# A change to a kernel

A Trainium2 kernel in raw Bass. Each change is traced through the code before it is run; then its result is given, and at the end why.

## The inputs

From the reference program:

~~~python
D_MODEL = 1024
BATCH = 1
SEQ = 128
DEPTH = 2
DEC_BATCH = 1
DEC_SEQ = 256
PAST_LEN = 128
GRID_W = 64
N_EVEN = (DEPTH + 1) // 2
N_ODD = DEPTH // 2
CHUNK = 128
Q_BLOCK = 128
RET_HEADS = 4
RET_DK = 128
RET_DV = 128
ML_HEADS = 4
ML_DK = 128
ML_DV = 128
GQA_HEADS = 8
GQA_KV_HEADS = 2
GQA_HD = 64
DIFF_HEADS = 4
DIFF_DH = 64
ROPE_THETA = 10000.0
PEER_HEADS = 8
N_KEYS = 128
N_EXPERTS = N_KEYS * N_KEYS
PK_DIM = 256
PK_TOPK = 16
PEER_BLOCK = 128
N_MOD = 6
ALPHA = (2 * DEPTH) ** 0.25
BETA = (8 * DEPTH) ** -0.25
LN_EPS = 1e-5
RMS_EPS = 1e-6
EVEN_WIDTHS = (RET_HEADS * RET_DK, RET_HEADS * RET_DK, RET_HEADS * RET_DV, RET_HEADS * RET_DV,
               ML_HEADS * ML_DK, ML_HEADS * ML_DK, ML_HEADS * ML_DV, ML_HEADS * ML_DV, 4 * ML_HEADS)
EVEN_IN = sum(EVEN_WIDTHS)
EVEN_MIX = RET_HEADS * RET_DV + ML_HEADS * ML_DV
ODD_IN = sum(ODD_WIDTHS)
ODD_MIX = GQA_HEADS * GQA_HD + DIFF_HEADS * 2 * DIFF_DH
~~~

The reference program's inputs, by name, type and shape:

~~~text
x_prompt: float32 [1, 128, 1024]
x_sample: float32 [1, 256, 1024]
state_ret: float32 [1, 1, 2, 4, 128, 128]
state_mlstm_C: float32 [1, 1, 2, 4, 128, 128]
state_mlstm_n: float32 [1, 1, 2, 4, 128]
state_mlstm_m: float32 [1, 1, 2, 4]
cache_gqa_k: float32 [1, 1, 128, 2, 64]
cache_gqa_v: float32 [1, 1, 128, 2, 64]
cache_diff_k: float32 [1, 1, 128, 4, 2, 64]
cache_diff_v: float32 [1, 1, 128, 4, 128]
c: float32 [1, 1024]
c_ctx: float32 [1024]
ada_w: float32 [2, 1024, 6144]
ada_b: float32 [2, 6144]
ln_g: float32 [2, 2, 1024]
ln_b: float32 [2, 2, 1024]
even_w_in: float32 [1, 1024, 4112]
even_b_gate: float32 [1, 16]
ret_decay_logit: float32 [1, 2, 4]
ret_gn_g: float32 [1, 512]
ml_gn_g: float32 [1, 512]
even_w_out: float32 [1, 1024, 1024]
odd_w_in: float32 [1, 1024, 2304]
q_norm_g: float32 [1, 64]
k_norm_g: float32 [1, 64]
diff_lambda: float32 [1, 4, 64]
diff_subln_g: float32 [1, 128]
odd_w_out: float32 [1, 1024, 1024]
peer_w_q: float32 [2, 1024, 2048]
peer_sub_keys: float32 [2, 2, 128, 128]
peer_u: float32 [2, 16384, 1024]
peer_v: float32 [2, 16384, 1024]
~~~

## The kernel

This version passes the check below. Parts that the changes do not touch are left out, as marked.

~~~python
from contextlib import ExitStack
import math
import numpy as np
import concourse.bass as bass
from concourse import mybir
from concourse.alu_op_type import AluOpType as ALU
F32 = mybir.dt.float32
F32R = mybir.dt.float32r
BF16 = mybir.dt.bfloat16
F16 = mybir.dt.float16
U32 = mybir.dt.uint32
ACT = mybir.ActivationFunctionType
AX = mybir.AxisListType.X
P = 128
D = 1024
KB = D // P
TT = 3
T = TT * P
DEPTH = 2
N_MOD = 6
H = 4
HW = H * P
# ... lines 23 to 27 left out
CH = 512
EVEN_CH = 256
JC = 4
ADA_CH = N_MOD * D // CH
# ... lines 32 to 40 left out
C_IDENT, C_IOTA, C_KEEPF, C_KEEPB, C_RELF, C_RELB = (P * n for n in range(6))
# ... lines 42 to 46 left out
class Steps:
    def __init__(self, eng, sem):
        self.eng, self.sem, self.n = eng, sem, 0
    def mark(self, ins):
        self.n += 1
        ins.then_inc(self.sem, 1)
    def wait(self):
        self.eng.wait_ge(self.sem, self.n)
# ... lines 55 to 57 left out
def build(nc, I, O):
# ... lines 59 to 65 left out
    def unique(name):
        names[name] = names.get(name, 0) + 1
        return f"{name}_{names[name]}"
    def sb(st, name, shape, dt=F32):
        return st.enter_context(nc.sbuf_tensor(unique(name), shape, dt))
    def ps(st, name, shape, dt=F32):
        return st.enter_context(nc.psum_tensor(unique(name), shape, dt))
    def sem(st, name):
        s = nc.alloc_semaphore(unique(name))
        taken_sems.append(s)
        return s
    with top:
        X = sb(top, "X", [P, TT, D])
        CST = sb(top, "CST", [P, C_ALL])
        MOD = sb(top, "MOD", [P, DEPTH, N_MOD * KB, 2])
        CT = sb(top, "cond_t", [P, KB, 2])
        B = sb(top, "ada_b_t", [P, DEPTH * N_MOD * KB])
# ... lines 83 to 85 left out
        ROOM = -(-nc.sbuf_base // 32) * 32
        WD = nc.dram_tensor("spread_gates", [P, T // TG, N_KEYS, TG], F32).ap()
        ident = CST[:, C_IDENT:C_IDENT + P]
        iota = CST[:, C_IOTA:C_IOTA + P]
        FIRST = 2 * ADA_CH // N_MOD * 2
        HALF_COLS = CH // 2
# ... lines 92 to 97 stand in the diff
                    mm = pe.matmul(PR[32 * i:32 * i + 2, m % 2, 0:HALF_COLS], CT[:, 4 * kk + i, :], AW[:, 4 * kk + i, :],
                                   start=(kk == 0), stop=(kk == 1))
            mm.then_inc(used, 1)
        def mod_columns(pe, PM, ROW, PICK, m, turned):
            for c in range(2):
                at = (m * 2 + c) * 2
                mm = pe.matmul(PM[:, at:at + 2], ROW[:, m % 2, c * P:(c + 1) * P], PICK[:, 0:2], start=True, stop=True)
            mm.then_inc(turned, 1)
        def mod_add(dve, v, l, PM, a, b):
            c = slice(a * KB, b * KB)
            v.seq(dve.tensor_tensor(MOD[:, l, c, :], PM[:, 2 * a * KB:2 * b * KB].rearrange("p (c j) -> p c j", j=2),
                                    B[:, (l * N_MOD + a) * KB:(l * N_MOD + b) * KB].unsqueeze(2).broadcast_to([P, (b - a) * KB, 2]), ALU.add))
            for part in (1, 4):
                if a <= part < b:
                    m = MOD[:, l, part * KB:(part + 1) * KB, :]
                    v.seq(dve.tensor_scalar_add(m, m, 1.0))
        def modulation():
            with ExitStack() as st:
                SLOTS = 4
                W = sb(st, "ada_w_ring", [P, SLOTS, KB, HALF_COLS])
                E = sb(st, "cond_e", [P, KB, 2])
                ROW = sb(st, "mod_rows", [P, 2, HALF_COLS])
                PICK = sb(st, "mod_pick", [P, 32])
                LNR = sb(st, "ln_in_rows", [2 * DEPTH * 2 * KB, P])
                PR = ps(st, "mod_row_ps", [P, 2, CH])
                PM = ps(st, "mod_ps", [P, N_MOD * KB * 2])
                PL = ps(st, "ln_ps", [P, 2 * DEPTH * 2 * KB])
                ln_in, ln_turned = sem(st, "ln_in"), sem(st, "ln_turned")
                w_in = [sem(st, f"ada_w_in{s}") for s in range(SLOTS)]
                small_in, rest_in, w_used, e_done, v_step, cond_ready, row_ready, turned, rows_zero, pick_made = (
                    sem(st, n) for n in ("small_in", "rest_in", "ada_w_used", "exp_done", "v_step", "cond_ready", "row_ready", "turned",
# ... lines 129 to 131 left out
                def _(sp):
                    sp.dma_start(CT[:, :, :], I["cond_t"]).then_inc(small_in, 16)
                    for m in range(FIRST):
                        if m >= SLOTS:
                            sp.wait_ge(w_used, m - SLOTS + 1)
                        sp.dma_start(W[:, m % SLOTS], ada_half(0, m)).then_inc(w_in[m % SLOTS], 16)
                @block.scalar
                def _(act):
                    act.wait_ge(small_in, 16)
                    act.activation(E[:, :, :], CT[:, :, :], ACT.Exp, scale=-1.0).then_inc(e_done, 1)
# ... lines 142 to 148 left out
                    for m in range(FIRST):
# ... lines 150 to 152 left out
                        act.activation(ROW[:, m % 2, :], PR[:, m % 2, 0:HALF_COLS], ACT.Copy).then_inc(row_ready, 1)
                @block.tensor
                def _(pe):
                    pe.wait_ge(cond_ready, 1)
                    pe.wait_ge(rows_zero, 2)
                    for m in range(FIRST):
                        pe.wait_ge(w_in[m % SLOTS], 16 * (m // SLOTS + 1))
                        if m >= 2:
                            pe.wait_ge(row_ready, m - 1)
                        mod_half(pe, PR, W[:, m % SLOTS], m, w_used)
                        if m:
                            if m == 1:
                                pe.wait_ge(pick_made, 1)
                            pe.wait_ge(row_ready, m)
                            mod_columns(pe, PM, ROW, PICK, m - 1, turned)
                    pe.wait_ge(row_ready, FIRST)
# ... lines 169 to 172 left out
                def _(dve):
                    v = Steps(dve, v_step)
                    for n in range(2):
                        dve.memset(PR[:, n, :], 0.0).then_inc(rows_zero, 1)
# ... lines 177 to 179 left out
                    dve.tensor_tensor(CT[:, :, :], CT[:, :, :], E[:, :, :], ALU.mult).then_inc(cond_ready, 1)
                    dve.wait_ge(rest_in, 16 * (2 + TT))
                    dve.tensor_reduce(PICK[:, :], ident.rearrange("p (j c) -> p c j", j=4), AX, ALU.add).then_inc(pick_made, 1)
# ... lines 183 to 186 left out
        def load_ahead(sp, loads):
            for to, source, landed in loads:
                sp.dma_start(to, source).then_inc(landed, 16)
        def transpose_modulate(HT, l, first, split=None, ahead=(), COLS=None, gate=True):
            with ExitStack() as st:
# ... lines 192 to 195 left out
                turned, act_took, dve_took, gate_done, cols, gate_took = (
                    sem(st, n) for n in ("turned", "act_took", "dve_took", "gate_done", "gate_cols_ready", "gate_took"))
                lo_done = sem(st, "lo_done")
# ... lines 199 to 226 left out
                def _(act):
                    for kb in range(0, KB, 2):
# ... lines 229 to 231 left out
                        act.activation(HT[:, kb, P:T], PT[:, kb % 4, P:T], ACT.Identity, scale=mod(first + 1, kb, 1),
                                       bias=mod(first, kb, 1)).then_inc(act_took, 1)
                    if gate:
                        act.wait_ge(gate_done, 1)
                    for c in range(2 if gate else 0):
                        act.activation(GATE[:, c, :], PG[:, c].rearrange("p a n -> p (a n)"), ACT.Copy).then_inc(gate_took, 1)
                @block.vector
                def _(dve):
                    for kb in range(1, KB, 2):
# ... lines 241 to 243 left out
                        dve.tensor_scalar(HT[:, kb, P:T], PT[:, kb % 4, P:T], mod(first + 1, kb, 1), mod(first, kb, 1),
                                          ALU.mult, ALU.add).then_inc(dve_took, 1)
# ... lines 246 to 254 left out
        def even_project(HT, HH, HL, W, w_in, QKT, RV, RG, MVA, MO, LI, FF, RT):
            DT, QD, KD, CD = RT
            with ExitStack() as st:
                SLOTS, PARTS, NCH = len(w_in), 2, 8 * HW // EVEN_CH
                HALVES = HW // EVEN_CH
# ... lines 260 to 270 left out
                AW = sb(st, "ada_w_ring", [P, 2, KB, HALF_COLS])
                ROW = sb(st, "mod_rows", [P, 2, HALF_COLS])
                PICK = sb(st, "mod_pick", [P, 32])
                COLS = sb(st, "gate_cols", [P, KB, 2, P])
                PR = ps(st, "mod_row_ps", [P, 2, CH])
                PM = ps(st, "mod_ps", [P, N_MOD * KB * 2])
# ... lines 277 to 279 left out
                aw_in = [sem(st, f"ada_w_in{n}") for n in range(2)]
                aw_used, row_ready, turned, rows_zero, pick_made, gate_mod, cols_made, gate_rows, gate_taken = (
                    sem(st, n) for n in ("ada_w_used", "row_ready", "turned", "rows_zero", "pick_made", "gate_mod", "gate_cols_made",
                                         "gate_rows", "gate_taken"))
# ... lines 284 to 312 left out
                def _(pe):
                    for n in range(NCH):
# ... lines 315 to 329 left out
                        pe.wait_ge(aw_in[n % 2], 16 * (n // 2 + 1))
                        if n == 0:
                            pe.wait_ge(rows_zero, 2)
                            pe.wait_ge(pick_made, 1)
                        if n >= 2:
                            pe.wait_ge(row_ready, n - 1)
                        mod_half(pe, PR, AW[:, n % 2], FIRST + n, aw_used)
                        if n:
                            pe.wait_ge(row_ready, n)
# ... lines 339 to 349 left out
                    pe.wait_ge(row_ready, NCH)
# ... lines 351 to 357 left out
                def _(act):
                    def high_part(n):
# ... lines 360 to 362 left out
                        act.activation(WH[:, n % PARTS], W[:, n % SLOTS], ACT.Copy).then_inc(w_hi, 1)
# ... lines 364 to 380 left out
                    for n in range(NCH):
                        if 2 <= n + 1 < NCH:
                            high_part(n + 1)
                        for i in range(items(n + 1) - items(n)):
# ... lines 385 to 394 left out
                            if what == 0:
                                act.activation(RV[:, t, heads, :], src.rearrange("p (h e) -> p h e", h=PER), ACT.Copy).then_inc(item_taken, 1)
                            elif what == 1:
                                g = half * TT + t
                                act.activation(RG[:, t, at], src, ACT.Copy).then_inc(rg_in, 1)
# ... lines 400 to 402 left out
                            elif what == 2:
                                act.activation(MVA[:, t, heads, 0:P], src.rearrange("p (h e) -> p h e", h=PER), ACT.Copy).then_inc(item_taken, 1)
                            else:
                                act.activation(MO[:, t, at], src, ACT.Sigmoid).then_inc(item_taken, 1)
                        act.wait_ge(aw_used, n + 1)
                        if n >= 2:
                            act.wait_ge(turned, n - 1)
                        act.activation(ROW[:, n % 2, :], PR[:, (FIRST + n) % 2, 0:HALF_COLS], ACT.Copy).then_inc(row_ready, 1)
                        if GATE_AT <= n < GATE_AT + 4:
                            c, half = divmod(n - GATE_AT, 2)
                            act.wait_ge(gate_rows, n - GATE_AT + 1)
                            act.activation(GATE[:, c, half * CH:(half + 1) * CH], PG[:, :], ACT.Copy).then_inc(gate_taken, 1)
# ... lines 415 to 419 left out
                def _(dve):
# ... lines 421 to 426 left out
                    for n in range(2):
                        dve.memset(PR[:, n, :], 0.0).then_inc(rows_zero, 1)
                    dve.tensor_reduce(PICK[:, :], ident.rearrange("p (j c) -> p c j", j=4), AX, ALU.add).then_inc(pick_made, 1)
# ... lines 430 to 440 left out
                    for n in range(NCH):
                        if 2 <= n + 1 < NCH:
                            low_part(n + 1)
                        what, half = divmod(n - NT, HALVES)
# ... lines 445 to 450 left out
                        if n == 5:
                            dve.wait_ge(turned, 4)
                            mod_add(dve, v, 0, PM, 2, 3)
                            dve.sem_inc(gate_mod, 1)
# ... lines 455 to 461 stand in the diff
                SU = sb(st, "state1", [P, 2, H, P])
                NS = sb(st, "prompt_state", [P, 2, H, P])
# ... lines 464 to 466 left out
                PA = ps(st, "att_ps", [P, 2, CH])
                PK = ps(st, "k_rows_ps", [P, 2, CH])
                PS = ps(st, "state_ps", [P, 2, CH])
                PO = ps(st, "out_ps", [P, 2, CH])
                s_in, att_done, att_t, k_done, k_rows, st_done, st_taken, o_done, o_taken, q_dec, out_st = (
                    sem(st, n) for n in ("state_in", "att_done", "att_t_ready", "k_turned", "k_rows_ready", "state_done",
                                         "state_taken", "o_done", "o_taken", "q_decayed_ready", "state_out"))
                block = st.enter_context(nc.Block())
                KINDS = ((0, 0), (0, 1), (1, 0), (2, 1))
# ... lines 476 to 481 stand in the diff
                @block.tensor
                def _(pe):
                    def begin(h):
# ... lines 485 to 487 left out
                        for t in range(TT):
                            mm = pe.matmul(PA[:, h % 2, t * P:(t + 1) * P], QKT[:, H + h, t * P:(t + 1) * P],
                                           QKT[:, h, t * P:(t + 1) * P], start=True, stop=True)
                        mm.then_inc(att_done, 1)
                        for t in range(TT):
                            mm = pe.transpose(PK[:, h % 2, t * P:(t + 1) * P], QKT[:, H + h, t * P:(t + 1) * P], ident)
# ... lines 494 to 518 left out
                def _(act):
                    def rows(h):
                        act.wait_ge(k_done, h + 1)
                        if h >= 2:
                            act.wait_ge(st_done, h - 1)
                        for n, (t, d) in enumerate(KINDS):
                            ins = act.activation(KR[:, h % 2, n, :], PK[:, h % 2, t * P:(t + 1) * P], ACT.Copy,
                                                 scale=KD[:, d * H + h:d * H + h + 1])
                        ins.then_inc(k_rows, 1)
                    rows(0)
                    rows(1)
                    for h in range(H):
                        act.wait_ge(o_done, h + 1)
                        act.activation(MIX[:, :, h, :], PO[:, h % 2, 0:T].rearrange("p (t e) -> p t e", t=TT),
                                       ACT.Copy).then_inc(o_taken, 1)
# ... lines 534 to 611 left out
        def restore_x(pool, LN, row_in, step, done):
            pool.wait_ge(row_in, 32)
            for t in range(TT):
                pool.tensor_tensor(X[:, t, :], X[:, t, :], LN[:, 0, :], ALU.mult).then_inc(step, 1)
                pool.wait_ge(step, t + 1)
                pool.tensor_tensor(X[:, t, :], X[:, t, :], LN[:, 1, :], ALU.add).then_inc(done, 1)
# ... lines 618 to 620 left out
        def out_project(MIX, MT, W, w_in, l, HH, HL, ahead, behind, RG=None):
            with ExitStack() as st:
# ... lines 623 to 630 left out
                normed, x_turned, x_taken, scaled = (sem(st, n) for n in ("normed", "x_turned", "x_taken", "scaled"))
# ... lines 632 to 738 left out
        def peer_front(l, M, shared, ada):
            (HH, HL, U, UH, UL, HG, V0, W0, PH_, HD, u_in, uh, ul, h_done, g_done, v0_in, w0_in, WQ, KEY, wq_in, key_in) = shared
            with ExitStack() as st:
# ... lines 742 to 788 left out
                if ada is not None:
                    PIECES, HALVES, SLOTS = 4 * ADA_CH, 2 * ADA_CH, 4
                    AW = M.at("ada_w_ring", M.v0, [P, SLOTS, 4, 256])
                    ROW, PICK = take["mod_rows"], take["mod_pick"]
                    PR = ps(early, "mod_row_ps", [P, 2, CH])
                    PM = ps(early, "mod_ps", [P, N_MOD * KB * 2])
                    aw_in = [sem(st, f"ada_w_in{n}") for n in range(SLOTS)]
                    aw_used, row_done, row_ready, mod_turned, rows_zero, pick_made, mod_made = (sem(st, n) for n in (
# ... lines 797 to 803 left out
                def ada_piece(m):
                    half, kg = divmod(m, 2)
                    n, hf = divmod(half, 2)
                    return I["ada_w"][ada * ADA_CH + n][:, 4 * kg:4 * kg + 4, 256 * hf:256 * hf + 256]
# ... lines 808 to 1226 left out
        def peer_experts(l, M, shared, out, behind, next_h):
            (HH, HL, U, UH, UL, HG, V0, W0, PH_, HD, u_in, uh, ul, h_done, g_done, v0_in, w0_in, WQ, KEY, wq_in, key_in) = shared
            with ExitStack() as st:
# ... lines 1230 to 1331 left out
                def _(act):
                    def high_part(n):
                        if n % JC == 0:
                            act.wait_ge(u_in[n // JC % 2], 16 * (n // (2 * JC) + 1))
                        act.activation(UH[:, n % 2, :], U[n // JC % 2][:, n % JC, :], ACT.Copy).then_inc(uh, 1)
                    def v_part(o):
# ... lines 1338 to 1342 left out
                        act.activation(hi, V[o // JC % 2][:, o % JC, :], ACT.Copy).then_inc(vh, 1)
# ... lines 1344 to 1366 left out
                def _(pool):
                    if out is not None:
                        pool.wait_ge(row_in, 32)
                        for t in range(TT - 1):
# ... lines 1371 to 1374 left out
                            pool.tensor_tensor(x, x, LN[:, 1, :], ALU.add).then_inc(x_ready, 1)
                        pool.wait_ge(x_ready, TT - 1)
                @block.vector
                def _(dve):
# ... lines 1379 to 1421 left out
                    if out is not None:
                        x, t = X[:, TT - 1, :], TT - 1
                        dve.wait_ge(row_in, 32)
                        for half in range(2):
                            c = slice(half * CH, (half + 1) * CH)
                            v.seq(dve.scalar_tensor_tensor(x[:, c], x[:, c], S[2][:, t, 0:1], LN[:, 0, c], ALU.subtract, ALU.mult))
                            dve.scalar_tensor_tensor(x[:, c], x[:, c], S[2][:, t, 2:3], LN[:, 1, c], ALU.mult, ALU.add).then_inc(x_last, 1)
                        dve.wait_ge(x_last, 2)
        def peer_buffers(l):
            M = Map(ROOM, nc.sbuf_usable_end - ROOM)
# ... lines 1432 to 1440 left out
            u_in = [sem(st, f"u_in{n}") for n in range(2)]
            wq_in = [sem(st, f"peer_w_in{n}") for n in range(2)]
            key_in = sem(st, "key_in")
# ... lines 1444 to 1447 left out
        def peer(l, buffers, out=None, behind=(), next_h=None):
            with ExitStack() as st:
# ... lines 1450 to 1455 left out
                HD = nc.dram_tensor(unique("hidden_early"), [P, EARLY // 4, 4, T], F32).ap()
                uh, ul, h_done, g_done, v0_in, w0_in = (sem(st, n) for n in (
# ... lines 1458 to 1464 stand in the diff
                SLOTS, PARTS, NW = len(w_in), 2, W[0].shape[-1]
                NCH = Z.shape[-1] // NW
# ... lines 1467 to 1473 left out
                PJ = ps(st, "proj_ps", [P, 4, CH])
                PG = ps(st, "gate_ps", [P, 2, 2, CH])
                ln_in, x_step, x_back, cols_made, gate_rows, gate_taken = (sem(st, n) for n in (
                    "ln_rows_in", "x_step", "x_restored", "gate_cols_made", "gate_rows", "gate_taken"))
                w_hi, w_lo = sem(st, "w_hi_ready"), sem(st, "w_lo_ready")
                g_in, done, taken, v_step, root_in, root_out, rows_ready, out_st = (
                    sem(st, n) for n in ("gain_in", "proj_done", "proj_taken", "v_step", "root_in", "root_out", "rows_ready", "rows_out"))
# ... lines 1481 to 1524 left out
                def _(act):
                    def high_part(n):
# ... lines 1527 to 1529 left out
                        for a in range(0, KB, 4):
                            act.activation(WH[:, n % PARTS, a:a + 4], W[n % SLOTS][:, a:a + 4], ACT.Copy).then_inc(w_hi, 1)
                    act.dma_start(QG[:, :], spread(I["qk_norm_g"], 2 * HD)).then_inc(g_in, 16)
                    high_part(0)
                    for n in range(NCH):
                        if n + 1 < NCH:
                            high_part(n + 1)
                        for t in range(TT):
                            item = n * TT + t
                            act.wait_ge(done, item + 1)
                            act.activation(Z[:, t, n * NW:(n + 1) * NW], PJ[:, item % 4, 0:NW], ACT.Copy).then_inc(taken, 1)
                        if n == 3:
                            act.wait_ge(gate_rows, 1)
                            for c in range(2):
                                act.activation(GATE[:, c, :], PG[:, c].rearrange("p a n -> p (a n)"), ACT.Copy).then_inc(gate_taken, 1)
# ... lines 1545 to 1548 left out
                def _(dve):
# ... lines 1550 to 1554 left out
                    def mean_squares():
# ... lines 1556 to 1560 left out
                        dve.tensor_scalar(MS[:, :, :], MS[:, :, :], 1.0 / HD, RMS_EPS, ALU.mult, ALU.add).then_inc(root_in, 1)
# ... lines 1562 to 1603 left out
        def attend(Z, GS, MIX, ahead):
            with ExitStack() as st:
# ... lines 1606 to 1628 left out
                UNITS = [(t, u) for t in (0, 1, 2) for u in range(8)]
# ... lines 1630 to 1700 left out
                def _(act):
                    for n, (dst, src) in enumerate(TURNS):
                        act.wait_ge(turned, n + 1)
                        act.activation(dst, banks(n)[:, 0:len(src) * P], ACT.Copy).then_inc(turn_taken, 1)
# ... lines 1705 to 1719 left out
                    for n, (t, u) in enumerate(UNITS):
# ... lines 1721 to 1726 left out
                        act.activation(ET[:, n % 2, :, 0:m], PT[:, :, 0:m], ACT.Copy).then_inc(t_taken, 1)
# ... lines 1728 to 1730 left out
                def _(dve):
# ... lines 1732 to 1735 left out
                    dve.tensor_reduce(NL[:, 0:2], TMP[:, 0, :].rearrange("p (a e) -> p a e", a=2), AX, ALU.add).then_inc(l_sum, 1)
# ... lines 1737 to 1748 left out
                    def heads(n):
# ... lines 1750 to 1756 left out
                        if u < 4:
                            v.mark(dve.tensor_scalar(MIX[:, t, u, 0:HD], PO[:, b, 0:HD], su[:, 0:1], None, ALU.mult))
                            dve.tensor_scalar(MIX[:, t, u, HD:P], PO[:, b, P:P + HD], su[:, 1:2], None, ALU.mult).then_inc(o_taken, 1)
                        else:
                            v.seq(dve.tensor_scalar(TMP[:, b, :], PO[:, b, P:2 * P], su[:, 1:2], None, ALU.mult))
                            dve.scalar_tensor_tensor(MIX[:, t, u, :], PO[:, b, 0:P], su[:, 0:1], TMP[:, b, :],
                                                     ALU.mult, ALU.add).then_inc(o_taken, 1)
# ... lines 1764 to 1768 left out
                    heads(len(UNITS) - 2)
                    heads(len(UNITS) - 1)
                    dve.wait_ge(o_taken, len(UNITS))
                    for t in range(TT):
                        v.mark(dve.tensor_tensor(SQ[:, t], MIX[:, t, 4:8, :], MIX[:, t, 4:8, :], ALU.mult))
                    v.wait()
                    v.seq(dve.tensor_reduce(MS[:, :, :], SQ[:, :, :, :], AX, ALU.add))
                    dve.tensor_scalar(MS[:, :, :], MS[:, :, :], 1.0 / P, RMS_EPS, ALU.mult, ALU.add).then_inc(root_in, 1)
                    dve.wait_ge(root_out, 1)
                    v.seq(dve.reciprocal(MS[:, :, :], MS[:, :, :]))
                    v.seq(dve.tensor_scalar_mul(SG[:, :], SG[:, :], 1.0 - LAM_INIT))
# ... lines 1780 to 1786 stand in the diff
                CU = sb(st, "mstate1", [P, 2, H, P + 1])
                NC = sb(st, "prompt_mstate", [P, 2, H, P + 1])
# ... lines 1789 to 1801 left out
                DEN = sb(st, "den", [P, 2, 2])
                HB = sb(st, "h_tmp", [P, 2, P])
                PB = ps(st, "m_ps", [P, 2, CH])
# ... lines 1805 to 1811 stand in the diff
                    sem(st, n) for n in (
                        "state_in", "m_in", "zeroed", "a_step", "v_step", "absf", "ln_done", "c_ready", "m_ready", "em_ready",
                        "cols_done", "small_done", "cols_ready", "small_ready", "mb_done", "mb_taken", "e_sub", "e_exp",
# ... lines 1815 to 1818 left out
                UNITS = [(t, d) for t in range(TT) for d in range(2)]
                scale_in = [(t, d) for t, d in UNITS if t]
                @block.sync
                def _(sp):
                    sp.dma_start(C0[:, :, :, :], I["state_mlstm"]).then_inc(s_in, 16)
# ... lines 1824 to 1830 stand in the diff
                    sp.wait_ge(cu_taken, H)
                    sp.dma_start(O["new_mlstm"], NC[:, :, :, :]).then_inc(out_st, 16)
                    sp.wait_ge(out_st, 48)
                @block.gpsimd
                def _(pool):
                    pool.memset(M0[:, :], 0.0).then_inc(zeroed, 1)
                    pool.memset(ONE[:, :], 1.0).then_inc(zeroed, 1)
# ... lines 1838 to 1845 stand in the diff
                        for t in range(TT):
                            mm = pe.transpose(PK[:, (n * TT + t) * R:(n * TT + t + 1) * R], src[:, t * P:(t + 1) * P],
                                              CST[0:R, C_IDENT:C_IDENT + R])
                    mm.then_inc(cols_done, 1)
                    for n in range(2 * H):
                        mm = pe.matmul(PA[:, n * 6:(n + 1) * 6], CST[0:R, C_SEL + n * P:C_SEL + (n + 1) * P],
                                       SM[:, :, :].rearrange("p t j -> p (t j)"), start=True, stop=True)
                    mm.then_inc(small_done, 1)
                    for u, (t, d) in enumerate(UNITS):
                        if u >= 2:
                            pe.wait_ge(mb_taken, u - 1)
                        for h in range(H):
                            n = d * H + h
# ... lines 1859 to 1864 stand in the diff
                            pe.wait_ge(att_taken, h)
                        for t in range(TT):
# ... lines 1867 to 1872 stand in the diff
                        if h:
                            pe.wait_ge(k_rows, h)
                            pe.wait_ge(cu_taken, h)
# ... lines 1876 to 1887 stand in the diff
                        t, h = divmod(n, H)
                        if n >= 2:
                            pe.wait_ge(num_taken, n - 1)
                        for d in range(2):
                            o = PN[:, n % 2, d * 256:d * 256 + P + 1]
                            mm = pe.matmul(o, EE[:, t, d, h, :], MVA[:, t, h, :], start=True, stop=(t == 0))
                            if t:
# ... lines 1895 to 1900 stand in the diff
                    a.seq(act.activation(LF[:, :], FF[:, :], ACT.Abs))
                    a.seq(act.activation(LF[:, :], LF[:, :], ACT.Exp, scale=-1.0))
                    act.activation(LF[:, :], LF[:, :], ACT.Ln, bias=1.0).then_inc(ln_done, 1)
                    act.wait_ge(m_ready, 1)
                    act.activation(EM[:, :], NM[:, :], ACT.Exp, scale=-1.0).then_inc(em_ready, 1)
                    act.wait_ge(win_sub, 6)
                    a.mark(act.activation(WOLD[:, :, :], WOLD[:, :, :], ACT.Exp))
                    act.activation(WIN[:, :, :], WIN[:, :, :], ACT.Exp).then_inc(win_exp, 1)
                    a.wait()
                    u4 = 0
                    for u, (t, d) in enumerate(UNITS):
                        if t:
                            act.wait_ge(q_sub, u4 + 1)
                            q = QS[:, t - 1, d, :, :]
                            act.activation(q, q, ACT.Exp, scale=-1.0).then_inc(q_exp, 1)
                            u4 += 1
                        act.wait_ge(e_sub, u + 1)
                        e = EE[:, t, d, :, :]
                        act.activation(e, e, ACT.Exp, scale=-1.0).then_inc(e_exp, 1)
                    act.wait_ge(win_exp, 1)
                    for h in range(H):
                        act.wait_ge(kt_done, h + 1)
                        if h >= 2:
                            act.wait_ge(cu_done, h - 1)
                        for n, (t, d) in enumerate(KINDS):
                            ins = act.activation(KW[:, h % 2, n, :], PK[:, t * P:(t + 1) * P], ACT.Copy, scale=WIN[:, n, h:h + 1])
                        ins.then_inc(k_rows, 1)
# ... lines 1928 to 1933 stand in the diff
                    dve.wait_ge(m_in, 32)
                    def rows(x, t, d):
                        a = x[32 * d:32 * d + H, t * P:(t + 1) * P]
                        return a[:, ::-1] if d else a
                    for t, d in UNITS:
                        v.mark(dve.tensor_tensor_scan(rows(BB, t, d), ONE[32 * d:32 * d + H, :], rows(LF, t, d), 0.0, ALU.mult, ALU.add))
                    v.wait()
                    v.seq(dve.tensor_tensor(CR[:, :], LI[:, :], BB[:, :], ALU.subtract))
                    for t, d in ((0, 0), (0, 1), (1, 0), (2, 1), (2, 0), (1, 1)):
                        r = slice(32 * d, 32 * d + H)
                        last = lambda x, t: x[r, t * P + (0 if d else P - 1):t * P + (1 if d else P)]
                        if t:
                            first = (t == 1) == (d == 0)
# ... lines 1947 to 1952 left out
                    dve.tensor_tensor(NM[:, :], BB[:, :], MM[:, :], ALU.add).then_inc(m_ready, 1)
# ... lines 1954 to 1956 left out
                    dve.tensor_copy(MC[:, :, :, :], PA[:, 0:48].rearrange("p (n t j) -> p n t j", n=2 * H, t=TT)).then_inc(small_ready, 1)
# ... lines 1958 to 1965 left out
                    for u, (t, d) in enumerate(UNITS):
# ... lines 1967 to 1972 left out
                        dve.tensor_tensor(e, mb, COL[:, 0, t, 32 * d:32 * d + H].unsqueeze(2).broadcast_to([P, H, P]),
                                          ALU.subtract).then_inc(mb_taken, 1)
                        dve.wait_ge(mb_taken, u + 1)
# ... lines 1976 to 1988 left out
                    for n, (t, d) in enumerate(scale_in):
                        dve.wait_ge(q_exp, n + 1)
                        q = QS[:, t - 1, d, :, :]
                        dve.tensor_tensor(q, q, QKT[:, 2 * H:3 * H, t * P:(t + 1) * P], ALU.mult).then_inc(q_ready, 1)
# ... lines 1993 to 1995 left out
                    for h in range(H):
                        dve.wait_ge(cu_done, h + 1)
                        dve.tensor_copy(NC[:, :, h, :], PC[:, 0, 0:2 * (P + 1)].rearrange("p (d e) -> p d e", d=2))
                        for d in range(2):
                            ins = dve.scalar_tensor_tensor(CU[:, d, h, :], C0[:, d, h, :], WOLD[:, d, h:h + 1],
                                                           PC[:, 1, d * (P + 1):(d + 1) * (P + 1)], ALU.mult, ALU.add)
                        ins.then_inc(cu_taken, 1)
                    for n in range(TT * H):
                        t, h = divmod(n, H)
                        b = n % 2
                        dve.wait_ge(num_done, n + 1)
                        num = PN[:, b, :].rearrange("p (d e) -> p d e", d=2)
# ... lines 2008 to 2011 left out
                        dve.scalar_tensor_tensor(HB[:, b, :], num[:, 1, 0:P], DEN[:, b, 1:2], HB[:, b, :],
                                                 ALU.mult, ALU.add).then_inc(num_taken, 1)
# ... lines 2014 to 2023 stand in the diff
            MO = sb(ev, "ml_gate", [P, TT, HW])
            LI = sb(ev, "log_i", [64, T])
            FF = sb(ev, "forget", [64, T])
            RT = (sb(ev, "ret_dt", [P, H, P]), sb(ev, "ret_qd", [P, 2 * H, P]), sb(ev, "ret_kd", [P, 2 * H]),
                  sb(ev, "ret_cd", [P, 2 * H]))
            with ExitStack() as pr:
                SLOTS = 2
                HH = sb(pr, "h_hi", [P, KB, T], F32R)
                HL = sb(pr, "h_lo", [P, KB, T], F32R)
                W = sb(pr, "even_w_ring", [P, SLOTS, KB, EVEN_CH])
                w_in = [sem(pr, f"even_w_in{n}") for n in range(SLOTS)]
# ... lines 2035 to 2044 stand in the diff
            out_project(MIX, HT, WO, wo_in, 0, HH, HL, [wq(0), key, u(1), wq(1)], [u(0)], RG)
        OW = [nc.alloc_sbuf_tensor_at(unique("odd_w_slot"), [P, KB, 384], F32, offset=ROOM + o)[:, :, :] for o in (77824, 93696)]
        ow_in = [sem(top, f"odd_w_in{n}") for n in range(2)]
        next_h = tuple(nc.alloc_sbuf_tensor_at(unique(n), [P, KB, T], F32R, offset=ROOM + o)[:, :, :] for n, o in (("h_hi", 12288), ("h_lo", 24576)))
        peer(0, bufs, None, [(OW[n], I["odd_w"][n], ow_in[n]) for n in range(2)], next_h)
        with ExitStack() as od:
# ... lines 2051 to 2055 left out
            MIX = sb(od, "mix", [P, TT, 2 * H, P])
# ... lines 2057 to 2062 left out
            WO = sb(od, "w_out", [P, 2, KB, CH])
            wo_in = sem(od, "w_out_in")
# ... lines 2065 to 2148 left out
    I = {n: nc.dram_tensor(f"in_{n}", v.shape, mybir.dt.from_np(v.dtype), kind="ExternalInput").ap()
         for n, v in arrays.items()}
# ... lines 2151 to 2159 left out
~~~

## The check

Each version is built for the chip and then run in the instruction-level simulator with its race detector on. The run must end, and the outputs must be finite and agree with the reference within bounds. A version can fail by a data race, a semaphore race, a deadlock, NaN or inf, wrong values, a read of memory that it has not written, or a refusal by the build. The simulator fills memory that was never written with NaN and refuses most reads of bytes that still belong to an earlier tile.

## Change 1, to the kernel above

~~~diff
--- before.py
+++ after.py
@@ -92,6 +92,9 @@
         def ada_half(l, m):
             n, hf = divmod(m, 2)
             return I["ada_w"][l * ADA_CH + n][:, :, HALF_COLS * hf:HALF_COLS * hf + HALF_COLS]
+        def ada_piece(l, m):
+            half, kk = divmod(m, 2)
+            return ada_half(l, half)[:, 4 * kk:4 * kk + 4, :]
         def mod_half(pe, PR, AW, m, used):
             for kk in range(2):
                 for i in range(4):
@@ -455,7 +458,7 @@
                     dve.wait_ge(sig_done, HALVES * TT)
                     dve.wait_ge(turned, NCH)
                     mod_add(dve, v, 0, PM, 3, N_MOD)
-        def retention(QKT, RV, MIX, RT):
+        def retention(QKT, RV, MIX, RT, ahead):
             DT, QD, KD, CD = RT
             with ExitStack() as st:
                 S0 = sb(st, "state0", [P, 2, H, P])
@@ -476,6 +479,7 @@
                 @block.sync
                 def _(sp):
                     sp.dma_start(S0[:, :, :, :], I["state_ret"]).then_inc(s_in, 16)
+                    load_ahead(sp, ahead)
                     sp.wait_ge(st_taken, H)
                     sp.dma_start(O["new_ret"], NS[:, :, :, :]).then_inc(out_st, 16)
                     sp.wait_ge(out_st, 16)
@@ -1458,7 +1462,7 @@
                     "uh_ready", "ul_ready", "h_done", "g_done", "v_in0", "w_in0"))
                 PH_ = ps(st, "hidden_ps", [P, 2, CH])
                 shared = (HH, HL, U, UH, UL, HG, V0, W0, PH_, HD, u_in, uh, ul, h_done, g_done, v0_in, w0_in, WQ, KEY, wq_in, key_in)
-                peer_front(l, M, shared, 1 if l == 0 else None)
+                peer_front(l, M, shared, None)
                 peer_experts(l, M, shared, out, behind, next_h)
         def odd_project(HH, HL, W, w_in, Z, GS, LN, COLS):
             with ExitStack() as st:
@@ -1780,7 +1784,7 @@
                     for t in range(TT):
                         v.seq(dve.tensor_tensor(MIX[:, t, 4:8, :], MIX[:, t, 4:8, :], MS[:, t, :].unsqueeze(2).broadcast_to([P, H, P]), ALU.mult))
                         v.seq(dve.tensor_tensor(MIX[:, t, 4:8, :], MIX[:, t, 4:8, :], SG[:, :].unsqueeze(1).broadcast_to([P, H, P]), ALU.mult))
-        def mlstm(QKT, MVA, MO, LI, FF, MIX, ahead):
+        def mlstm(QKT, MVA, MO, LI, FF, MIX, AW, aw_in, ahead):
             with ExitStack() as st:
                 R = 64
                 C0 = sb(st, "mstate0", [P, 2, H, P + 1])
@@ -1805,7 +1809,14 @@
                 PA = ps(st, "att_ps", [P, CH])
                 PK = ps(st, "k_ps", [P, CH])
                 PC = ps(st, "c_ps", [P, 2, CH])
-                PN = ps(st, "num_ps", [P, 2, CH])
+                PN = PB
+                PR = ps(st, "mod_row_ps", [P, 2, CH])
+                PM = PA[:, T:T + N_MOD * KB * 2]
+                ROW = sb(st, "mod_rows", [P, 2, HALF_COLS])
+                PICK = sb(st, "mod_pick", [P, 32])
+                HALVES = 2 * ADA_CH
+                rows_zero, pick_made, aw_used, row_ready, mod_turned = (sem(st, n) for n in (
+                    "rows_zero", "pick_made", "ada_w_used", "row_ready", "mod_turned"))
                 (s_in, m_in, zeroed, a_step, v_step, absf, ln_done, c_ready, m_ready, em_ready, cols_done, small_done,
                  cols_ready, small_ready, mb_done, mb_taken, e_sub, e_exp, att_done, att_taken, kt_done, k_rows, win_sub, win_exp,
                  wt_ready, q_sub, q_exp, q_ready, cu_done, cu_taken, num_done, num_taken, out_st) = (
@@ -1824,7 +1835,12 @@
                     sp.wait_ge(zeroed, 1)
                     for d in range(2):
                         sp.dma_start(M0[32 * d:32 * d + H, :], I["state_m"][d]).then_inc(m_in, 16)
-                    load_ahead(sp, ahead)
+                    for m in range(3, 2 * HALVES):
+                        if m >= 4:
+                            sp.wait_ge(aw_used, m - 3)
+                        sp.dma_start(AW[m % 4], ada_piece(1, m)).then_inc(aw_in[m % 4], 16)
+                        if m in (24, 36):
+                            load_ahead(sp, ahead[m // 12 - 2:m // 12 - 1])
                     sp.wait_ge(m_ready, 1)
                     sp.dma_start(O["new_m"][0], NM[0:H, P - 1:P]).then_inc(out_st, 16)
                     sp.dma_start(O["new_m"][1], NM[32:32 + H, 0:1]).then_inc(out_st, 16)
@@ -1838,8 +1854,30 @@
                     pool.memset(MM[:, :], 0.0).then_inc(zeroed, 1)
                     pool.memset(BB[:, :], 0.0).then_inc(zeroed, 1)
                     pool.memset(SM[:, :, :], 0.0).then_inc(zeroed, 1)
+                    for half in range(HALVES):
+                        pool.wait_ge(aw_used, 2 * half + 2)
+                        if half >= 2:
+                            pool.wait_ge(mod_turned, half - 1)
+                        pool.tensor_copy(ROW[:, half % 2, :], PR[:, half % 2, 0:HALF_COLS]).then_inc(row_ready, 1)
                 @block.tensor
                 def _(pe):
+                    def ada(first, many):
+                        for half in range(first, first + many):
+                            for kk in range(2):
+                                m = 2 * half + kk
+                                pe.wait_ge(aw_in[m % 4], 16 * (m // 4 + 1))
+                                if kk == 0 and half >= 2:
+                                    pe.wait_ge(row_ready, half - 1)
+                                for i in range(4):
+                                    mm = pe.matmul(PR[32 * i:32 * i + 2, half % 2, 0:HALF_COLS], CT[:, 4 * kk + i, :], AW[m % 4][:, i, :],
+                                                   start=(kk == 0), stop=(kk == 1))
+                                mm.then_inc(aw_used, 1)
+                            if half:
+                                pe.wait_ge(row_ready, half)
+                                mod_columns(pe, PM, ROW, PICK, half - 1, mod_turned)
+                    pe.wait_ge(rows_zero, 2)
+                    pe.wait_ge(pick_made, 1)
+                    ada(0, 6)
                     pe.wait_ge(m_ready, 1)
                     pe.wait_ge(em_ready, 1)
                     for n, src in enumerate((CR, EM)):
@@ -1859,6 +1897,8 @@
                             mm = pe.matmul(PB[:, u % 2, h * P:(h + 1) * P], CST[0:R, C_SEL + n * P:C_SEL + (n + 1) * P],
                                            MM[:, t * P:(t + 1) * P], start=True, stop=True)
                         mm.then_inc(mb_done, 1)
+                        if u % 2:
+                            ada(6 + u // 2, 1)
                     pe.wait_ge(small_ready, 1)
                     for h in range(H):
                         if h:
@@ -1867,6 +1907,8 @@
                             mm = pe.matmul(PA[:, t * P:(t + 1) * P], QKT[:, 3 * H + h, t * P:(t + 1) * P],
                                            QKT[:, 2 * H + h, t * P:(t + 1) * P], start=True, stop=True)
                         mm.then_inc(att_done, 1)
+                        if h % 2:
+                            ada(9 + h // 2, 1)
                     pe.wait_ge(cols_ready, 1)
                     pe.wait_ge(s_in, 16)
                     for h in range(H):
@@ -1876,12 +1918,15 @@
                         for t in range(TT):
                             mm = pe.transpose(PK[:, t * P:(t + 1) * P], QKT[:, 3 * H + h, t * P:(t + 1) * P], ident)
                         mm.then_inc(kt_done, 1)
+                        ada(11 + 2 * h + (h > 0), 1)
                         pe.wait_ge(k_rows, h + 1)
                         for n, (t, d) in enumerate(KINDS):
                             mm = pe.matmul(PC[:, n // 2, n % 2 * (P + 1):(n % 2 + 1) * (P + 1)], KW[:, h % 2, n, :],
                                            MVA[:, t, h, :], start=True, stop=True)
                         mm.then_inc(cu_done, 1)
+                        ada(12 + 2 * h + (h > 0), 1 if h else 2)
                     pe.wait_ge(cu_taken, H)
+                    pe.wait_ge(mb_taken, len(UNITS))
                     pe.wait_ge(wt_ready, 6)
                     pe.wait_ge(q_ready, 4)
                     for n in range(TT * H):
@@ -1895,6 +1940,10 @@
                                 c = C0 if (t == 1) == (d == 0) else CU
                                 mm = pe.matmul(o, QS[:, t - 1, d, h, :], c[:, d, h, :], start=False, stop=True)
                         mm.then_inc(num_done, 1)
+                        if n % 3 == 1:
+                            ada(20 + n // 3, 1)
+                    pe.wait_ge(row_ready, HALVES)
+                    mod_columns(pe, PM, ROW, PICK, HALVES - 1, mod_turned)
                 @block.scalar
                 def _(act):
                     a = Steps(act, a_step)
@@ -1928,6 +1977,9 @@
                 @block.vector
                 def _(dve):
                     v = Steps(dve, v_step)
+                    for n in range(2):
+                        dve.memset(PR[:, n, :], 0.0).then_inc(rows_zero, 1)
+                    dve.tensor_reduce(PICK[:, :], ident.rearrange("p (j c) -> p c j", j=4), AX, ALU.add).then_inc(pick_made, 1)
                     dve.wait_ge(ln_done, 1)
                     v.seq(dve.scalar_tensor_tensor(LF[:, :], FF[:, :], 0.0, LF[:, :], ALU.min, ALU.subtract))
                     dve.wait_ge(zeroed, 5)
@@ -2014,10 +2066,14 @@
                         dve.wait_ge(num_taken, n + 1)
                         v.mark(dve.tensor_tensor(MIX[:, t, H + h, :], HB[:, b, :], MO[:, t, h * P:(h + 1) * P], ALU.mult))
                     v.wait()
+                    dve.wait_ge(mod_turned, HALVES)
+                    mod_add(dve, v, 1, PM, 0, N_MOD)
         modulation()
         with ExitStack() as ev:
+            ht_at = -(-nc.sbuf_base // 32) * 32
             HT = sb(ev, "HT", [P, KB, T])
             QKT = sb(ev, "qk_t", [P, 4 * H, T])
+            rv_at = -(-nc.sbuf_base // 32) * 32
             RV = sb(ev, "ret_v", [P, TT, H, P])
             RG = sb(ev, "ret_gate", [P, TT, HW])
             MVA = sb(ev, "ml_v", [P, TT, H, P + 1])
@@ -2035,10 +2091,13 @@
                 transpose_modulate(HT, 0, 0, (HH, HL), [(W[:, n], I["even_w"][n], w_in[n]) for n in range(SLOTS)], gate=False)
                 even_project(HT, HH, HL, W, w_in, QKT, RV, RG, MVA, MO, LI, FF, RT)
             MIX = sb(ev, "mix", [P, TT, 2 * H, P])
-            retention(QKT, RV, MIX, RT)
+            AW = [nc.alloc_sbuf_tensor_at(unique("ada_w_ring"), [P, 4, HALF_COLS], F32, offset=o)[:, :, :]
+                  for o in (ht_at, ht_at + 4096, ht_at + 8192, rv_at)]
+            aw_in = [sem(ev, f"next_ada_w_in{n}") for n in range(len(AW))]
+            retention(QKT, RV, MIX, RT, [(AW[m], ada_piece(1, m), aw_in[m]) for m in range(3)])
             WO = sb(ev, "w_out", [P, 2, KB, CH])
             wo_in = sem(ev, "w_out_in")
-            mlstm(QKT, MVA, MO, LI, FF, MIX, [(WO[:, n], I["even_w_out"][n], wo_in) for n in range(2)])
+            mlstm(QKT, MVA, MO, LI, FF, MIX, AW, aw_in, [(WO[:, n], I["even_w_out"][n], wo_in) for n in range(2)])
             renew_semaphores(wo_in)
             bufs = peer_buffers(0)
             M, HH, HL, U, HG, WQ, KEY, u_in, wq_in, key_in, wq, u, key = bufs
~~~

### Trace

**Step 1. The hunks in order.**
- `ada_piece(l, m)`: half of an `ada_half`, shape [P, 4, 256].
- `retention(..., ahead)`: its SP queue issues `load_ahead` after the `S0` load.
- `peer_front(l, M, shared, None)`: the layer-1 modulation no longer runs there.
- `mlstm` takes `AW, aw_in`. `PN = PB`, `PR` is a new two-bank PSUM tensor, `PM` is a slice of `PA`, `ROW` and `PICK` are new SBUF, and five semaphores are added.
- SP: pieces 3 to 47 go into four slots, with the two `WO` loads at m = 24 and 36.
- GpSimd: 24 copies from `PR` to `ROW`.
- PE: `ada(first, many)` is threaded through the existing loops, with a new wait on `mb_taken` and a closing `mod_columns`.
- DVE: memsets of `PR`, the `PICK` reduction, and at the end `mod_add(dve, v, 1, PM, 0, N_MOD)`.
- Caller: `ht_at`, `rv_at`, four `AW` tensors at fixed offsets, `aw_in`, and the new arguments.

**Step 2. Piece shapes and counts.** `ADA_CH = 6 * 1024 // 512 = 12`, so `HALVES = 24` and there are 48 pieces. Piece 0 is half 0, kk 0; piece 47 is half 23, kk 1. A piece is 4 * 256 * 4 = 4096 bytes per partition. The matmul uses `CT[:, 4 * kk + i, :]` with `AW[m % 4][:, i, :]`, which is the matching quarter of the contraction. The indices agree.

**Step 3. Does PE process every half exactly once?** `ada(0, 6)` gives 0 to 5. In the unit loop u = 1, 3, 5 give 6, 7, 8. In the attention loop h = 1, 3 give 9, 10. In the state loop h = 0 gives 11, then 12 and 13; h = 1 gives 14 and 15; h = 2 gives 16 and 17; h = 3 gives 18 and 19. In the last loop n = 1, 4, 7, 10 give 20 to 23. All 24 occur once and in order. `mod_columns` runs for half - 1 each time and for 23 at the end, so `mod_turned` reaches 24, the value DVE awaits.

**Step 4. Slots and their waits.** Retention loads m = 0, 1, 2 into slots 0 to 2; mlstm continues at m = 3 in slot 3. For m = 4, `sp.wait_ge(aw_used, 1)`: piece 0 has been consumed, so slot 0 is free. For m = 24 the wait is 21, meaning pieces 0 to 20 are done, and piece 20 is the previous user of slot 0. For m = 47 it is 44, covering piece 43 in slot 3. PE waits `16 * (m // 4 + 1)`: 16 for piece 0, 112 for piece 24, 192 for piece 47. Each slot has its own semaphore and one load in flight, so a wait cannot be met by another load's increments.

**Step 5. Memory under the slots.** `HT` is 8 * 384 * 4 = 12288 bytes, exactly three slots at `ht_at`, `+4096`, `+8192`. `RV` is 3 * 4 * 128 * 4 = 6144 bytes, and slot 3 takes 4096 of it. Retention is not passed `HT`, so loading there during retention collides with nothing printed. `RV` is read by retention, but slot 3 is first filled in mlstm, a later block. `out_project` takes `HT` after mlstm, whose PE has consumed the pieces by then. How the builder treats overlapping fixed allocations in detail is not in the printed lines, though `OW` uses the same call.

**Step 6. PSUM space.** `PB` 2, `PA` 1, `PK` 1, `PC` 2 and `PR` 2 make 8 banks of 8. `PM` covers columns 384 to 480 of `PA`, inside the 512 of the bank, and attention uses columns 0 to 383. The space fits.

**Step 7. `PN = PB`.** The numerator matmuls write the banks that the `mb` matmuls wrote. DVE reads `PB` up to its sixth `mb_taken`. PE now has `pe.wait_ge(mb_taken, len(UNITS))`, which is 6, before the first numerator. Later reads are guarded by `num_taken`. This reuse is ordered.

**Step 8. `PM` inside the bank of `PA`.** Can PE write the bank while DVE reads it? PE marks `small_done` after its writes to `PA[:, 0:48]`, and DVE then runs `dve.tensor_copy(MC[:, :, :, :], PA[:, 0:48]...)`, incrementing `small_ready`. PE waits for `small_ready` only after the unit loop. At u = 1, `ada(6, 1)` calls `mod_columns(..., 5, ...)`, writing `PA` columns 404 to 407. At u = 1 no `mb_taken` wait applies, because `u >= 2` is false. The printed lines order nothing between that copy and this write. The Trainium skill's PSUM page says two engines on one bank and quadrant collide even at disjoint columns. This is a possible bank conflict at run time, if the program gets that far.

**Step 9. The GpSimd evacuation.** The new lines are `pool.wait_ge(aw_used, 2 * half + 2)` and `pool.tensor_copy(ROW[:, half % 2, :], PR[:, half % 2, 0:HALF_COLS])`. For half 0 the wait is 2, for half 12 it is 26, for half 23 it is 48; the `ROW` slot is protected by `mod_turned` at half - 1. The counts hold. Is the operand legal for the engine? `PR = ps(st, "mod_row_ps", [P, 2, CH])`, and `ps` enters `nc.psum_tensor`, so the source is in PSUM. The block is `@block.gpsimd`, so `pool` is GpSimd. The PSUM page states that GpSimd has no PSUM port, and that any such operand fails the back end's verifier with "GPSIMD Instructions cannot access PSUM". The two earlier evacuations of a tensor of this name, in `modulation` and `even_project`, are `act.activation(ROW...)`. Nothing in the diff moves the data to SBUF first. The suspicion is confirmed, and it does not depend on any schedule.

**Step 10. The remaining additions.** `dve.memset(PR[:, n, :], 0.0)` is an fp32 VectorE write to PSUM, which is legal, and PE waits `rows_zero` at 2. `PICK` is built from `ident` and awaited by `pick_made`. `mod_add` reads `PM` in PSUM with `B` in SBUF, one PSUM input. With `ada` set to `None`, `MOD[:, 1]` is filled here before layer 1 uses it. `ahead[m // 12 - 2:m // 12 - 1]` gives entry 0 at m = 24 and entry 1 at m = 36, so both `WO` loads are issued.

**Step 11. Weighing.** Two faults appear. The bank sharing in Step 8 would be a conflict during simulation. The GpSimd read of PSUM in Step 9 is certain for all 24 copies, and it is an operand rule met when the kernel is built, before any instruction runs. The forecast is a refusal by the build.

Verdict before the run: the build refuses it (chance of passing: 3 in 100).

### Result

The version was refused by the build.

~~~text
ValueError: I-2314 (InstTensorCopy): ins[0], tensor 'mod_row_ps_3', is in PSUM, which the Pool engine (nc.gpsimd) cannot read or write, and the compiler refuses it. Issue this instruction on nc.vector or nc.scalar, or give it a tensor in SBUF
  line 2211, in kernel: build(nc, I, O)
  line 2100, in build: mlstm(QKT, MVA, MO, LI, FF, MIX, AW, aw_in, [(WO[:, n], I["even_w_out"][n], wo_in) for n in range(2)])
  line 1850, in mlstm: @block.gpsimd
  line 1861, in _: pool.tensor_copy(ROW[:, half % 2, :], PR[:, half % 2, 0:HALF_COLS]).then_inc(row_ready, 1)
~~~

## Why change 1 failed

Another version passed the same check. Against the failing version (the hunks that bear on the fault; 5 others are left out):

~~~diff
--- before.py
+++ after.py
@@ -1854,11 +1854,6 @@
                     pool.memset(MM[:, :], 0.0).then_inc(zeroed, 1)
                     pool.memset(BB[:, :], 0.0).then_inc(zeroed, 1)
                     pool.memset(SM[:, :, :], 0.0).then_inc(zeroed, 1)
-                    for half in range(HALVES):
-                        pool.wait_ge(aw_used, 2 * half + 2)
-                        if half >= 2:
-                            pool.wait_ge(mod_turned, half - 1)
-                        pool.tensor_copy(ROW[:, half % 2, :], PR[:, half % 2, 0:HALF_COLS]).then_inc(row_ready, 1)
                 @block.tensor
                 def _(pe):
                     def ada(first, many):
@@ -1940,16 +1934,23 @@
                                 c = C0 if (t == 1) == (d == 0) else CU
                                 mm = pe.matmul(o, QS[:, t - 1, d, h, :], c[:, d, h, :], start=False, stop=True)
                         mm.then_inc(num_done, 1)
-                        if n % 3 == 1:
-                            ada(20 + n // 3, 1)
+                        if n % 2 and n // 2 < HALVES - START - 13:
+                            ada(START + 13 + n // 2, 1)
                     pe.wait_ge(row_ready, HALVES)
                     mod_columns(pe, PM, ROW, PICK, HALVES - 1, mod_turned)
                 @block.scalar
                 def _(act):
                     a = Steps(act, a_step)
+                    def rows(first, many):
+                        for half in range(first, first + many):
+                            act.wait_ge(aw_used, 2 * half + 2)
+                            if half >= 2:
+                                act.wait_ge(mod_turned, half - 1)
+                            act.activation(ROW[:, half % 2, :], PR[:, 0:HALF_COLS], ACT.Copy).then_inc(row_ready, 1)
                     a.seq(act.activation(LF[:, :], FF[:, :], ACT.Abs))
                     a.seq(act.activation(LF[:, :], LF[:, :], ACT.Exp, scale=-1.0))
                     act.activation(LF[:, :], LF[:, :], ACT.Ln, bias=1.0).then_inc(ln_done, 1)
+                    rows(0, START)
                     act.wait_ge(m_ready, 1)
                     act.activation(EM[:, :], NM[:, :], ACT.Exp, scale=-1.0).then_inc(em_ready, 1)
                     act.wait_ge(win_sub, 6)
@@ -1966,6 +1967,9 @@
                         act.wait_ge(e_sub, u + 1)
                         e = EE[:, t, d, :, :]
                         act.activation(e, e, ACT.Exp, scale=-1.0).then_inc(e_exp, 1)
+                        if u % 2:
+                            rows(START + u // 2, 1)
+                    rows(START + 3, 2)
                     act.wait_ge(win_exp, 1)
                     for h in range(H):
                         act.wait_ge(kt_done, h + 1)
@@ -1974,11 +1978,12 @@
                         for n, (t, d) in enumerate(KINDS):
                             ins = act.activation(KW[:, h % 2, n, :], PK[:, t * P:(t + 1) * P], ACT.Copy, scale=WIN[:, n, h:h + 1])
                         ins.then_inc(k_rows, 1)
+                        rows(START + 5 + 2 * h, 2)
+                    rows(START + 13, HALVES - START - 13)
                 @block.vector
                 def _(dve):
                     v = Steps(dve, v_step)
-                    for n in range(2):
-                        dve.memset(PR[:, n, :], 0.0).then_inc(rows_zero, 1)
+                    dve.memset(PR[:, :], 0.0).then_inc(rows_zero, 1)
                     dve.tensor_reduce(PICK[:, :], ident.rearrange("p (j c) -> p c j", j=4), AX, ALU.add).then_inc(pick_made, 1)
                     dve.wait_ge(ln_done, 1)
                     v.seq(dve.scalar_tensor_tensor(LF[:, :], FF[:, :], 0.0, LF[:, :], ALU.min, ALU.subtract))
~~~

The build reports that `ins[0]` of the Pool copy, tensor `mod_row_ps_3`, is in PSUM. The line is `pool.tensor_copy(ROW[:, half % 2, :], PR[:, half % 2, 0:HALF_COLS])` under `@block.gpsimd`. `PR = ps(st, "mod_row_ps", [P, 2, CH])` takes its memory from `nc.psum_tensor`. The first such copy is refused when `build` traces it, whatever its semaphores hold. The deciding rule stands in the message and in the Trainium skill's PSUM page: GpSimd has no PSUM access.

The earlier evacuations of a tensor named `mod_row_ps`, in `modulation` and `even_project`, are safe because `act.activation(ROW[...], PR[...], ACT.Copy)` runs on the scalar engine, which may read PSUM.

The repair deletes the Pool loop and adds `rows(first, many)` to the scalar block, with the same waits on `aw_used` and `mod_turned` and the same increment of `row_ready`. It calls it for the first `START` halves, for three in the unit loop, two after that loop, two after each `h` (eight), and then for the last `HALVES - START - 13`. That is `HALVES`, or 24, in all; the value of `START` is not in the printed hunks. This cures the fault, since the copy moves to an engine with PSUM access.

On a chip. The build refuses this version, so no program exists and nothing reaches a chip.

The trace in hindsight. The forecast was right, and by the right cause. Step 9 decided it, tracing `PR` to `nc.psum_tensor` and `pool` to GpSimd.

Step 2 has false words. It says "the matching quarter of the contraction": a piece holds 4 of the 8 row blocks, a half, and each matmul takes one block, an eighth.

Step 8's bank sharing was not run, because the build stopped first. Its account holds in the printed lines: at `u = 1` nothing printed orders the write to columns 404 to 407 after the copy of `PA[:, 0:48]`. Step 11's words that it "would be a conflict during simulation" go further than Step 8's "possible", and nothing run shows it. The passing version's printed hunks index `PR` without a bank, as in `PR[:, 0:HALF_COLS]`, but where its `PM` lies is not printed, so they do not show whether the sharing remains. Step 5 leaned on unseen builder behaviour; the traceback shows only that the build got past the `AW` allocations and into `mlstm` before the refusal.

To carry over. When a PSUM evacuation is moved to another engine's block, follow each operand back to its allocator and check that the new engine may access PSUM; GpSimd may not, however well its semaphore counts add up.
